# A change to a kernel

A Trainium2 kernel in raw Bass. Each change is traced through the code before it is run; then its result is given, and at the end why.

## The inputs

From the reference program:

~~~python
D_MODEL = 1024
BATCH = 1
SEQ = 512
DEPTH = 1
N_META = 16
BLOCK = 128
WINDOW = 128
HEAD_DIM = 64
A_HEADS = D_MODEL // 256
A_V_DIM = 2 * HEAD_DIM
A_WIDTH = A_HEADS * A_V_DIM
B_HEADS = D_MODEL // 128
B_KV_HEADS = max(1, B_HEADS // 4)
B_GROUP = B_HEADS // B_KV_HEADS
B_WIDTH = B_HEADS * HEAD_DIM
D_FF = -(-8 * D_MODEL // (3 * 256)) * 256
EPS = 1e-6
QA_W = A_HEADS * 2 * HEAD_DIM
KA_W = A_HEADS * 2 * HEAD_DIM
VA_W = A_WIDTH
QB_W = B_WIDTH
KB_W = B_KV_HEADS * HEAD_DIM
VB_W = B_KV_HEADS * HEAD_DIM
GATE_W = D_MODEL
PROJ_W = QA_W + KA_W + VA_W + QB_W + KB_W + VB_W + 2 * GATE_W
DEPTH_2 = 2
N_A_LAYERS = (DEPTH_2 + 1) // 2
N_C_LAYERS = DEPTH_2 // 2
D_FF_2 = 4 * D_MODEL
NEG = -1e30
CONV_WIDTH = D_MODEL // 2
CONV_GROUPS = 8
CONV_K = 3
MLA_HEADS = 8
MLA_NOPE = 64
MLA_ROPE = 32
MLA_V = 64
MLA_KV_RANK = 256
MLA_Q_RANK = 3 * MLA_KV_RANK
ROPE_THETA = 10000.0
MLA_Q_BLOCK = 128
A_IN = 3 * CONV_WIDTH + MLA_Q_RANK + MLA_KV_RANK + MLA_ROPE
NSA_HEADS = 16
def setup_inputs(seed=0):
    out = dict(first_inputs(seed))
    for name, value in second_inputs(seed + 1).items():
        if name != "x":
            out[name + "_2"] = value
    return out
def setup_inputs(seed=0):
    import zlib
    import numpy as np
    out = dict(_drawn_inputs(seed))
    spreads = {}
    factors = {'subln_gain': 3.862,
     'sink_logits': 8.0,
     'a_q_norm_2': 8.0,
     'a_kv_norm_2': 4.289,
     'c_cmp_pe_k_2': 8.0}
    for name, (base, spread) in spreads.items():
        noise = np.random.default_rng([zlib.crc32(name.encode()), seed]).standard_normal(out[name].shape)
        drawn = base * np.exp(spread * noise) if base else spread * noise
        out[name] = __import__('jax').numpy.asarray(drawn.astype(out[name].dtype))
    for name, factor in factors.items():
        out[name] = (out[name] * factor).astype(out[name].dtype)
    return out
~~~

## The kernel

This version passes the check below. Parts that the changes do not touch are left out, as marked.

~~~python
from collections import defaultdict
from contextlib import ExitStack
import numpy as np
import concourse.bass as bass
from concourse import mybir
from concourse.alu_op_type import AluOpType as ALU
ACT = mybir.ActivationFunctionType
AX = mybir.AxisListType
F32 = mybir.dt.float32
F16 = mybir.dt.float16
BF16 = mybir.dt.bfloat16
P = 128
T = 512
# ... lines 14 to 17 left out
KD = D // P
HD = 64
FF1 = 2816
KFF1 = FF1 // P
FF2 = 4096
KFF2 = FF2 // P
EPS = 1e-6
WS = 64.0
NEG = -1e30
NCMP = 31
NCP = 32
CL = 32
LINIT = 0.2
MLA_SCALE = 96.0 ** -0.5
TPU = 8
UW = TPU * P
RING = 66
RAW = 6
LOADS = 10
WR = 8
LOOK = 6
LEAD = 4
LEADS = ("qa", "ffgu", "cv", "up0a", "kvc", "up1a")
SIX = ("ffgu", "cv", "up0a", "up0b", "up1a", "up1b")
# ... lines 42 to 49 stand in the diff
RAWS = ("A21", "A22", "A11", "A12")
HELD_IN = {"A11": "A11", "A22": "A22", "A12": "A12", "S2": "A22", "S3": "A21", "S1": "A11", "S4": "A12"}
FREED_BY = {"A21": "S3", "A22": "S4", "A11": "S1", "A12": "S4"}
N_READ = 6
class Stage:
    def __init__(self, name, kind, n, k, width, o0, tau0):
        self.name, self.kind, self.n, self.k, self.width, self.o0, self.tau0 = name, kind, n, k, width, o0, tau0
        self.first_ms, self.banks = [], []
    def tile(self, j, k):
        if self.name in LEADS and j < LEAD:
            return self.tau0 + k * LEAD + j
        return self.tau0 + (j * self.k + k if self.kind == "T" else k * self.width)
    def factor(self, g, x, k):
        return self.tau0 + (len(PRODUCTS) * g + x) * self.k + k
    def last(self):
        return self.o0 + self.n - 1
class Ring:
    def __init__(self, size):
        self.size, self.at, self.held = size, 0, [-1] * size
    def place(self, n, who):
        if self.at + n > self.size:
            self.at = 0
        a = self.at
        before = max(self.held[a:a + n])
# ... lines 74 to 76 left out
class Plan:
    def __init__(self):
# ... lines 79 to 131 left out
        self.at, self.after = zip(*(hold.place(n, v) for v, n in enumerate(self.size)))
# ... lines 133 to 137 left out
        self.bank, self.before = [], []
        turn, last = 0, {}
        for s in self.order:
# ... lines 141 to 149 left out
            for j in range(s.n):
# ... lines 151 to 154 left out
                elif s.name in BANKS:
                    b = BANKS[s.name][j]
# ... lines 157 to 183 left out
    def tile(self):
# ... lines 185 to 194 left out
        self.open = self.size[-1] < TPU
# ... lines 196 to 215 left out
            self.out_ms.append(ends[x][0])
            self.out_tau.append(ends[x][1])
        self.o += N_READ
    def step(self, tau, last, close=False):
        self.tile()
        self.open = self.open and not close
        ends = not self.open
        if last or ends:
            self.ms += 1
            self.marks.add((tau, 0))
        if last:
            self.out_ms.append(self.ms)
            self.out_tau.append(tau)
            self.o += 1
        if ends:
            self.unit_ms[self.unit[tau]] = self.ms
        self.tau += 1
    def reach(self, tau, look, stop):
        now = self.unit[tau]
        v = now + 1
        while v < min(now + 1 + look, stop) and (self.after[v] < 0 or self.after[v] <= now - 2):
            v += 1
        return v
# ... lines 239 to 245 stand in the diff
     ("va", "N", NQ, KD, 4), ("vb", "N", NQ, KD, 1)]
    + [x for n in range(KD) for x in ((f"mrg_ga{n}", "T", 1, KD, 1), (f"mrg_gb{n}", "T", 1, KD, 1),
                                      (f"mrg_a{n}", "T", 1, 4, 1), (f"mrg_b{n}", "T", 1, 4, 1))]
    + [("wo", "T", KD, KD, 1), ("ffgu", "T", 2 * KFF1, KD, 1), ("ffd0", "T", 1, KFF1, 1), ("ffds", "S", 3, KFF1 // 2, 1), ("ffd7", "T", 1, KFF1, 1),
       ("cv", "T", 12, KD, 1), ("ckv", "T", 2, KD, 1), ("kr", "T", 1, KD, 1), ("cq", "T", 6, KD, 1),
       ("kn", "T", 4, 2, 1), ("qr", "T", 2, 6, 1), ("qn", "T", 4, 6, 1), ("vm", "N", NQ, 2, 4),
       ("awo", "T", KD, KD, 1), ("up0a", "T", UP_A, KD, 1)] + down(0, "a") + [("up0b", "T", KFF2 - UP_A, KD, 1)] + down(0, "b")
    + [
       ("kvc", "T", 4, KD, 1), ("ks", "T", 2, KD, 1), ("kw", "T", 2, KD, 1), ("ck1", "T", 1, CL, 1), ("q2", "T", 4, KD, 1),
       ("cv1", "T", 1, CL, 1), ("q2b", "T", 4, KD, 1), ("ck2", "T", 1, 1, 1), ("cv2", "T", 1, 1, 1), ("gt", "N", NQ, KD, 1),
       ("vv", "N", NQ, KD, 4),
       ("cwo", "T", KD, KD, 1), ("up1a", "T", UP_A, KD, 1)] + down(1, "a") + [("up1b", "T", KFF2 - UP_A, KD, 1)] + down(1, "b")
)
RHS = [("x0", 8), ("qa", 4), ("qb", 4), ("ka", 4), ("kb", 1), ("ya", 4), ("yb", 4), ("mrg", 8), ("x1", 8), ("ff", KFF1), ("xb", 8), ("conv", 4),
       ("ckv", 2), ("cq", 6), ("kr", 1), ("kn", 4), ("qr", 2), ("qn", 4), ("ymla", 4), ("p1", 8), ("h0", KFF2), ("pe", 1), ("p2", 8), ("z", 4),
       ("ks", 2), ("kw", 2), ("hid", 1), ("q2", 4), ("hid2", 1), ("q2b", 4), ("ynsa", 8), ("p3", 8), ("h1", KFF2)]
SRC = [("mrg", 8), ("ff", KFF1), ("xb", 8), ("conv", 4), ("p1", 8), ("p2", 8), ("hid", 2),
       ("p3", 8), ("out", 16)]
SQUARES = [("x0", 8), ("x1", 8), ("x2", 8), ("xb", 8), ("ckv", 2), ("cq", 6), ("ma", 8), ("p1", 8),
           ("mb", 8), ("p2", 8), ("mc", 8), ("p3", 8), ("md", 8)]
DIRECT = ("x2", "ma", "mb", "mc", "md")
AHEAD = {"x2": 8, "ma": 2, "mb": 4, "mc": 2, "md": 8}
HALVED = tuple(AHEAD)
# ... lines 269 to 274 left out
PL = Plan()
# ... lines 276 to 364 left out
        return t if t is not None and t.kind.name in ("diff", "win") else None
# ... lines 366 to 379 left out
def make_rings():
    nat, turn, free = {}, {}, {}
    for name, r in RUNS.items():
        own = {"nat": 0, "turn": 0}
        last = {}
        def place(table, key, done, which):
# ... lines 386 to 392 left out
            last[b] = done
# ... lines 394 to 427 left out
def const_columns():
    p = np.arange(P)
    c = np.arange(3 * P)
    parts = []
    def put(name, a):
        a = np.asarray(a, np.float32).reshape(P, -1)
        at = sum(x.shape[1] for x in parts)
        CONST[name] = (at, at + a.shape[1])
        parts.append(a)
# ... lines 437 to 447 left out
    keep_to = sum(x.shape[1] for x in parts)
# ... lines 449 to 464 left out
    return np.ascontiguousarray(np.concatenate(parts, axis=1)), keep_to
# ... lines 466 to 472 left out
def aux_rows():
# ... lines 474 to 508 left out
    return np.ascontiguousarray(np.concatenate([a.reshape(HD, -1) for a in out.values()], axis=1))
# ... lines 510 to 520 left out
def splits(s, j):
    return 1 if s.name in LEADS and j < LEAD else 2 if s.kind == "S" else s.k // TPU + 1
def build_program(nc, x_in, stream, consts, params, aux, out):
    ctx = ExitStack()
    with ctx:
# ... lines 526 to 615 left out
        hp, m_at = pair(0, [UP_A // 2, 4 * T])
# ... lines 617 to 703 left out
        pS = ctx.enter_context(nc.psum_tensor("pS", [P, 4, 512], F32))
# ... lines 705 to 714 left out
        lo_split = sem("lo_split")
        half_hi = sem("half_hi")
        half_lo = sem("half_lo")
        mm_done = sem("mm_done")
        evicted = sem("evicted")
# ... lines 720 to 781 left out
        first_copied = sem("first_copied")
# ... lines 783 to 789 left out
        S = PL.st
# ... lines 791 to 793 left out
        def out_bank(o):
            b = PL.bank[o]
            return pS[:, b, :] if b < 4 else (pT, pO)[b - 4][:, 0, :]
# ... lines 797 to 821 left out
        def out_to(m, n):
            return X[:, n, 0:T] if m == "x2" else m_view(m, n)
# ... lines 824 to 889 left out
        def _(pe):
            unit = [-1]
            def weights(tau, n=1):
                u = PL.unit[tau]
                if tau < TPU // 2:
# ... lines 895 to 903 left out
            def out_T(s, j, rhs, n_cols=T, meta=None, rhs_wait=None, inside=None):
                o = s.o0 + j
                bank_free(o)
                ps = out_bank(o)[:, 0:n_cols]
# ... lines 908 to 926 left out
            def out_halves(s, m, rhs):
# ... lines 928 to 931 left out
                for half, ps in enumerate((pT[:, 0, 0:HT], out_bank(o)[:, HT:T])):
# ... lines 933 to 961 left out
                    out_halves(s, m, rhs)
                    halved_norm(m)
                else:
                    out_T(s, KD - 1, rhs, inside=lambda: early_sum(m))
                    direct_norm(m)
            def product(s, g, x, ops, copies, k0, k1):
                name, b, op = PRODUCTS[x]
                free = s.banks[g][b]
                if name == "A12":
                    pe.wait_ge(first_copied, copies + g + 1)
                elif k0 == 0 and free >= 0:
                    pe.wait_ge(evicted, free + 1)
                ps = (pS[:, b, 0:HT] if b < 4 else (pT, pO)[b - 4][:, 0, 0:HT])
                a = slice(op * HT, op * HT + HT)
                for k in range(k0, k1):
                    tau = s.factor(g, x, k)
                    wh, wl = weights(tau)
                    oh, ol = ops[0][:, k, a], ops[1][:, k, a]
                    pe.matmul(ps, wh, oh, start=k == 0 and name != "A12", stop=False, skip_group_check=True)
                    pe.matmul(ps, wh, ol, start=False, stop=False, skip_group_check=True)
                    mm = pe.matmul(ps, wl, oh, start=False, stop=k == s.k - 1, skip_group_check=True)
                if k1 == s.k:
                    mm.then_inc(mm_done, 1)
# ... lines 985 to 1006 stand in the diff
                if k % 2 == 0:
                    pe.wait_ge(rhs_ready, r + k + 1)
                tile_T(s, 0, rhs, k, k + 1)
            def tile_T(s, j, rhs, k0, k1):
                o = s.o0 + j
                if k0 == 0:
                    bank_free(o)
                for k in range(k0, k1):
                    tau = s.tile(j, k)
                    wh, wl = weights(tau)
                    pe.matmul(out_bank(o), wh, rhs(0, k), start=k == 0, stop=False)
                    pe.matmul(out_bank(o), wh, rhs(1, k), start=False, stop=False)
                    mm = pe.matmul(out_bank(o), wl, rhs(0, k), start=False, stop=k == s.k - 1)
                    if (tau, 0) in PL.marks:
                        mm.then_inc(mm_done, 1)
            def out_N(s, lhs, meta=None):
                for t in range(NQ):
                    tile_N(s, lhs, t, 0, s.k, meta if t == 0 else None)
            def tile_N(s, lhs, t, k0, k1, meta=None):
                w = s.width * P
                if k0 == 0:
                    bank_free(s.o0 + t)
                a = slice(t * P, (t + 1) * P)
                ps = out_bank(s.o0 + t)[:, a if s.name == "gt" else slice(0, w)]
# ... lines 1031 to 1046 left out
            def lead(s, name, then):
                r = PL.r[name]
                for k in range(s.k):
                    pe.wait_ge(rhs_hi, r + k + 1)
                    for j in range(LEAD):
# ... lines 1052 to 1055 left out
                        ps = out_bank(o)
# ... lines 1057 to 1059 left out
                    for j in range(LEAD):
                        tau = s.tile(j, k)
                        wh, wl = weights(tau)
                        mm = pe.matmul(out_bank(s.o0 + j), wh, xa[1][:, k, 0:T], start=False, stop=k == s.k - 1)
# ... lines 1064 to 1225 left out
            def rest_mla(x):
                if x in (0, 2, 3):
                    tile_T(S["qn"], 3, of(cqs), (0, 0, 2, 4)[x], (2, 2, 4, 6)[x])
# ... lines 1229 to 1298 left out
            down([S["ffd0"], S["ffds"], S["ffd7"]], ffh, PL.r["ff"], 0, "x2")
# ... lines 1300 to 1317 left out
            pe.wait_ge(rhs_ready, PL.r["ckv"] + 2)
            for j in range(2):
                out_T(S["kn"], j, of(cks))
            norm_sum("cq")
            for j in range(2, 4):
                out_T(S["kn"], j, of(cks))
            norm_spread("cq")
            out_T(S["qr"], 0, of(cqs), rhs_wait=PL.r["cq"])
            out_T(S["qr"], 1, of(cqs))
            out_T(S["qn"], 0, of(cqs))
            rope(1, S["qr"].o0)
            rope(2, S["qr"].o0 + 1)
            for j in range(1, 3):
                out_T(S["qn"], j, of(cqs))
            pe.wait_ge(zeroed, ZERO_MLA)
            pe.wait_ge(rope_laid, 16 * 8)
            pe.wait_ge(evicted, S["qn"].o0 + 1)
            attention(RUNS["mla"], rest_mla)
            pe.wait_ge(rhs_ready, PL.r["p1"])
            for j in range(KD - 1):
                out_T(S["awo"], j, of(mx))
            out_last(S["awo"], "ma", of(mx))
            def mlp(lay, p_in, h, m):
# ... lines 1341 to 1347 stand in the diff
            mlp(0, "p1", "h0", "mb")
            lead(S["kvc"], "p2", "ks")
            for j in range(2):
                out_T(S["kw"], j, xr)
            pe.wait_ge(rhs_ready, PL.r["ks"])
            for c, (name, queries) in enumerate((("ck1", "q2"), ("cv1", "q2b"))):
                s = S[name]
                bank_free(s.o0)
                ps = out_bank(s.o0)[:, 0:3 * NCMP].rearrange("p (a n) -> p a n", a=3)
                for k in range(CL):
                    tau = s.tile(0, k)
                    wh, wl = weights(tau)
                    at = k % 16 * 32 + k // 16
                    rh, rl = (z[q][:, 2 * c:2 * c + 3, at:at + NCMP] for q in range(2))
                    f, l = k == 0, k == CL - 1
                    pe.matmul(ps, wh, rh, start=f, stop=False)
                    pe.matmul(ps, wh, rl, start=False, stop=False)
                    mm = pe.matmul(ps, wl, rh, start=False, stop=l)
                    if (tau, 0) in PL.marks:
                        mm.then_inc(mm_done, 1)
                for j in range(4):
                    out_T(S[queries], j, xr)
            out_T(S["ck2"], 0, lambda q, k: hid[q][:, 0, 0:2 * NCMP], n_cols=2 * NCMP, rhs_wait=PL.r["hid"])
            s = S["cv2"]
            bank_free(s.o0)
            pe.wait_ge(rhs_ready, PL.r["hid2"] + 1)
            wh, wl = weights(s.tau0)
            for a in range(2):
                ps = out_bank(s.o0)[0:NCMP, a * P:(a + 1) * P]
# ... lines 1377 to 1393 left out
        def _(act):
            n_hi = [0]
            stop = [whole_units("mrg_ga0")]
            def split_hi(tau_last, look=LOOK, most=WR):
# ... lines 1398 to 1402 left out
                        to += 1
                while n_hi[0] < min(to, max(now + 1, most)):
                    v = n_hi[0]
                    u = PL.raw[v]
                    to_, from_ = w_hi[:, held(v)], w_raw[:, loaded(u)]
                    if PL.after[v] >= 0:
                        act.wait_ge(mm_done, PL.unit_ms[PL.after[v]])
                    if v in first_sums:
                        act.wait_ge(pool_summed, first_sums[v] + 1)
                    elif sum_of(v) is None:
                        act.wait_ge(raw_loaded[u % LOADS], 16 * (u // LOADS + 1))
                    else:
                        act.wait_ge(summed, sum_of(v) + 1)
                    if v == 0:
                        act.activation(to_[:, 0:UW // 2], from_[:, 0:UW // 2], ACT.Copy, scale=WS).then_inc(half_hi, 1)
                        act.activation(to_[:, UW // 2:UW], from_[:, UW // 2:UW], ACT.Copy, scale=WS).then_inc(hi_split, 1)
                    else:
                        act.activation(to_, from_, ACT.Copy, scale=WS).then_inc(hi_split, 1)
                    n_hi[0] += 1
            def first_copy(s, g, copies, f):
                ms, tau = s.first_ms[g]
                split_hi(tau, look=0)
                act.wait_ge(evicted, s.o0 + (N_READ * (g - 1) + 2 if g else 0))
# ... lines 1426 to 1434 stand in the diff
                for g in range(s.n):
                    first_copy(s, g, copies, f)
                    for x in (0, 1, 3, 5):
                        out_of(s, N_READ * g + x)
                    if m is not None:
                        act.wait_ge(evicted, s.o0 + N_READ * g + N_READ)
                        for n in (2 * g + 1, 2 * g + 2):
                            square(PL.q[m] + n, out_to(m, n))
                    if g == 0 and m == "mb":
                        act.wait_ge(bias_laid, 1)
                        hi(PL.r["pe"], z[0][:, 2, :], src[:, 1, :])
                if m is not None:
                    halved_norm(parts[2], m)
            def pair_hi(r, dst, made):
                hi(r, dst[0][:, 0:2 * T], src[:, :, :].rearrange("p a b -> p (a b)"))
                act.wait_ge(tokens_mixed, made)
                hi(r + 1, dst[0][:, 2 * T:4 * T], sums)
            def out_of(s, j=0):
                split_hi(PL.out_tau[s.o0 + j], most=splits(s, j))
            def hi(r, dst, a, scale=1.0):
                act.activation(dst, a, ACT.Identity, scale=scale).then_inc(rhs_hi, 1)
            def hi_parts(name, dst):
                for n, (a, j) in enumerate(dst):
# ... lines 1458 to 1464 left out
            def norm_copy(name, after_mm=True, meta=False, to=None):
# ... lines 1466 to 1473 left out
                f = 1.0 / WS if after_mm else 1.0
# ... lines 1475 to 1484 left out
            def halved_norm(s, m):
# ... lines 1486 to 1489 left out
                if m in ("x2", "mb", "md"):
                    act.wait_ge(half_taken, n)
                    act.activation(square_at(q)[:, 0:HT], out_to(m, KD - 1)[:, 0:HT], ACT.Square).then_inc(half_squared, 1)
                else:
                    act.wait_ge(half_done, n)
                    act.activation(square_at(q)[:, 0:HT], pT[:, 0, 0:HT], ACT.Square, scale=1.0 / WS).then_inc(half_squared, 1)
# ... lines 1496 to 1500 left out
                if m in ("x2", "mb", "md"):
                    act.wait_ge(evicted, o + 1)
                    act.activation(square_at(q)[:, HT:T], out_to(m, KD - 1)[:, HT:T], ACT.Square).then_inc(squared, 1)
                else:
                    act.wait_ge(mm_done, PL.out_ms[o])
                    act.activation(square_at(q)[:, HT:T], out_bank(o)[:, HT:T], ACT.Square, scale=1.0 / WS).then_inc(squared, 1)
# ... lines 1507 to 1647 left out
            for n in range(KD):
# ... lines 1649 to 1656 left out
                hi(PL.r["mrg"] + n, mg[0][:, n, :], src[:, n % 2, :], 0.5 / WS)
# ... lines 1658 to 1672 left out
            down([S["ffd0"], S["ffds"], S["ffd7"]], 0, 0.5 / WS, "x2")
# ... lines 1674 to 1712 left out
                    for n in range(KD - 1):
                        out_of(s, n)
                        act.wait_ge(evicted, s.o0 + n + 1)
                        square(PL.q[m] + n, m_view(m, n))
                    halved_norm(s, m)
                if p_name is None:
                    return
                for n in range(KD):
                    act.wait_ge(computed, PL.s[p_name] + n + 1)
                    hi(PL.r[p_name] + n, xa[0][:, n, 0:T], X[:, n, 0:T], pcol(g_in, n))
                    square(PL.q[p_name] + n, X[:, n, 0:T])
            def up_part(s, lay, r, n0):
                for n in range(s.n):
                    x = n0 + n
                    out_of(s, n)
                    act.wait_ge(evicted, s.o0 + n + 1)
                    if x >= 2:
                        act.wait_ge(rhs_ready, r + x - x % 2 - 1)
                    act.activation(src[:, n % 2, :], tmp[:, n % 2, :], ACT.Square, scale=1.0 / WS).then_inc(hidden, 1)
                    if n % 2:
                        act.wait_ge(hidden, KFF2 * lay + x + 1)
                        pair_hi(r + x - 1, [a[:, n // 2, :] for a in hp], KFF1 // 2 + KFF2 // 2 * lay + x // 2 + 1)
            def mlp(lay, p_in, h, m):
# ... lines 1736 to 1742 stand in the diff
            mlp(0, "p1", "h0", "mb")
            post_norm(None, "mb", "g_pre1", "p2")
            norm_copy("p2")
            for j in range(4):
                out_of(S["kvc"], j)
                act.wait_ge(evicted, S["kvc"].o0 + j + 1)
                hi(PL.r["z"] + j, z_row(0, j), by_place(src[:, j % 2, :]))
            for j in range(2):
                head_parts("ks", j, lambda half: k1h[:, 0, group_of(4 * j, half), :])
            for j in range(2):
                head_parts("kw", j, lambda half: k1h[:, 1, group_of(4 * j, half), :])
            for c, (name, queries, h) in enumerate((("ck1", "q2", "hid"), ("cv1", "q2b", "hid2"))):
                out_of(S[name], 0)
                act.wait_ge(tanh_in, 1 + c + 1)
                act.activation(tmp[:, 2, 0:2 * NCMP], tmp[:, 2, 0:2 * NCMP], ACT.Tanh,
                               scale=0.7978845608028654).then_inc(act_out, 1)
                act.wait_ge(computed, PL.s["hid"] + c + 1)
                hi(PL.r[h], hid[0][:, c, 0:2 * NCMP], src[:, c, 0:2 * NCMP], 0.5)
                for j in range(4):
                    head_parts(queries, j, lambda half: q1h[:, 8 * c + 2 * j + half, :])
            out_of(S["ck2"], 0)
            out_of(S["cv2"], 0)
            for j in range(NQ):
                out_of(S["gt"], j)
            for t in range(NQ):
# ... lines 1768 to 1777 left out
        def _(dve):
# ... lines 1779 to 1791 left out
            def split_lo(tau_last, look=LOOK, most=WR):
                now, most = PL.unit[tau_last], n_lo[0] + most
                to = PL.reach(tau_last, look, stop[0]) if look else now + 1
                while n_lo[0] < min(to, max(now + 1, most)):
# ... lines 1796 to 1800 left out
                    if v == 0:
                        a = UW // 2
                        dve.wait_ge(half_hi, 1)
                        dve.scalar_tensor_tensor(out=lo_[:, 0:a], in0=from_[:, 0:a], scalar=WS, in1=hi_[:, 0:a],
                                                 op0=ALU.mult, op1=ALU.subtract).then_inc(half_lo, 1)
                    dve.wait_ge(hi_split, v + 1)
                    dve.scalar_tensor_tensor(out=lo_[:, a:], in0=from_[:, a:], scalar=WS, in1=hi_[:, a:],
# ... lines 1808 to 1826 left out
            def out_of(s, j=0):
                o = s.o0 + j
                split_lo(PL.out_tau[o], most=splits(s, j))
                dve.wait_ge(mm_done, PL.out_ms[o])
                return out_bank(o)
# ... lines 1832 to 1844 left out
            def norm_rstd(name, n=D, meta=False, to=None):
# ... lines 1846 to 1859 left out
                if meta:
                    link(dve.tensor_scalar(rn[0:M, NQ:NQ + 1], rt[0:M, 1, NQ:NQ + 1], 1.0 / WS, None, ALU.mult))
                if to is not None:
                    link(dve.tensor_scalar(to[:, 0:NQ], rt[:, 1, 0:NQ], 1.0 / WS, None, ALU.mult))
            def norm_done(name):
                rs_unit[0] = 1.0
                if name in LOGS:
                    rs_unit[0] = 1.0 / WS
# ... lines 1868 to 2245 left out
            for n in range(KD):
# ... lines 2247 to 2256 left out
                lo(PL.r["mrg"] + n, mg[1][:, n, :], src[:, n % 2, :], mg[0][:, n, :], 0.5 / WS)
# ... lines 2258 to 2261 left out
            for n in range(KD + 1):
                if n < KD:
                    residual(S["wo"], n, 1.0 / WS)
# ... lines 2265 to 2280 left out
            def pair_lo(p, name, dst, at=None):
                r, x = PL.r[name] + 2 * p, p if at is None else at
                lo(r, dst[1][:, x, 0:2 * T], src[:, :, :].rearrange("p a b -> p (a b)"), dst[0][:, x, 0:2 * T])
                lo(r + 1, dst[1][:, x, 2 * T:4 * T], sums, dst[0][:, x, 2 * T:4 * T])
            s = S["ffgu"]
            for n in range(KFF1):
                evict(s, 2 * n, tmp[:, 0, :])
                if n and n % 2 == 0:
                    pair_lo(n // 2 - 1, "ff", ffh)
                if n:
                    dve.wait_ge(computed, PL.s["ff"] + n)
                evict(s, 2 * n + 1, tmp[:, 2, :])
                dve.wait_ge(act_out, 17 + n + 1)
                link(dve.scalar_tensor_tensor(out=tmp[:, 3, :], in0=tmp[:, 1, :], scalar=1.0, in1=tmp[:, 0, :],
                                              op0=ALU.add, op1=ALU.mult))
                sync()
                dve.tensor_tensor(src[:, n % 2, :], tmp[:, 3, :], tmp[:, 2, :], ALU.mult).then_inc(computed, 1)
                if n % 2:
                    dve.wait_ge(computed, PL.s["ff"] + n + 1)
                    mix_tokens()
            pair_lo(KFF1 // 2 - 1, "ff", ffh)
            def taken_to(m, dst, ps, f, to_add):
                if to_add:
                    return dve.scalar_tensor_tensor(out=dst, in0=ps, scalar=f, in1=dst, op0=ALU.mult, op1=ALU.add)
# ... lines 2305 to 2311 stand in the diff
                out_of(s, N_READ * g + 1)
                dve.wait_ge(first_copied, copies + g + 1)
                dve.scalar_tensor_tensor(out=yc, in0=b, scalar=f, in1=x1c, op0=ALU.mult, op1=ALU.subtract).then_inc(evicted, 1)
                dve.wait_ge(evicted, o + 2)
                dve.scalar_tensor_tensor(out=zc[:, 0:HT], in0=e, scalar=f, in1=yc, op0=ALU.mult, op1=ALU.add).then_inc(evicted, 1)
                out_of(s, N_READ * g + 3)
                dve.scalar_tensor_tensor(out=zc[:, HT:T], in0=d, scalar=-f, in1=yc, op0=ALU.mult, op1=ALU.add).then_inc(evicted, 1)
                dve.wait_ge(evicted, o + 4)
                if to_add:
                    link(dve.tensor_tensor(low, low, zc, ALU.add))
                    link(dve.tensor_tensor(top[:, HT:T], top[:, HT:T], zc[:, HT:T], ALU.subtract))
                    sync()
                dve.scalar_tensor_tensor(out=in_two(low), in0=twice(c), scalar=-f, in1=in_two(low if to_add else zc), op0=ALU.mult,
                                         op1=ALU.add).then_inc(evicted, 1)
                out_of(s, N_READ * g + 5)
                if to_add:
                    taken_to(m, top[:, HT:T], pO[:, 0, 0:HT], f, True).then_inc(evicted, 1)
                else:
                    dve.scalar_tensor_tensor(out=top[:, HT:T], in0=pO[:, 0, 0:HT], scalar=f, in1=zc[:, HT:T], op0=ALU.mult,
# ... lines 2331 to 2339 stand in the diff
                    if squares:
                        for n in (0,) if g == 0 else (2 * g - 1, 2 * g):
                            add_square(m, n)
                    if g == 0 and m == "mb" and squares:
                        lay_bias()
                if not squares:
                    return
                s = parts[2]
                for n in (KD - 3, KD - 2):
                    add_square(m, n)
                split_lo(PL.out_tau[s.o0], look=0)
                dve.wait_ge(half_done, HALVED.index(m) + 1)
                taken_to(m, out_to(m, KD - 1)[:, 0:HT], pT[:, 0, 0:HT], f, to_add).then_inc(half_taken, 1)
            parts = [S["ffd0"], S["ffds"], S["ffd7"]]
            down(parts, "x2", 0, 0.5 / WS, True, True)
            s, i = S["ffd7"], HALVED.index("x2") + 1
            dve.wait_ge(half_rs, i)
            for n in range(AHEAD["x2"]):
                if n == AMONG["x2"]:
                    formed(s, 0)
                    ps = out_bank(s.o0)
                    dve.scalar_tensor_tensor(out=X[:, KD - 1, HT:T], in0=ps[:, HT:T], scalar=0.5 / WS, in1=X[:, KD - 1, HT:T],
                                             op0=ALU.mult, op1=ALU.add).then_inc(evicted, 1)
                    split_lo(PL.out_tau[s.o0], most=splits(s, 0))
# ... lines 2364 to 2435 left out
            def post_norm(s, m, g_post, next_, g_in=None):
                def taken(n):
                    dve.tensor_scalar(m_view(m, n), out_bank(s.o0 + n), 1.0 / WS, None, ALU.mult).then_inc(evicted, 1)
                ahead = AHEAD.get(m, 0)
                if m in HALVED:
                    o, i = s.last(), HALVED.index(m) + 1
                    if s.n == KD:
# ... lines 2443 to 2450 left out
                        dve.tensor_scalar(m_view(m, KD - 1)[:, 0:HT], pT[:, 0, 0:HT], 1.0 / WS, None, ALU.mult).then_inc(half_taken, 1)
                    dve.wait_ge(half_rs, i)
                    def second_half():
# ... lines 2454 to 2456 left out
                        taken_to(m, m_view(m, KD - 1)[:, HT:T], out_bank(o)[:, HT:T], 1.0 / WS, s.n < KD).then_inc(evicted, 1)
# ... lines 2458 to 2483 left out
                    if n and g_in is not None:
                        lo(PL.r[next_] + n - 1, xa[1][:, n - 1, 0:T], X[:, n - 1, 0:T], xa[0][:, n - 1, 0:T], pcol(g_in, n - 1))
                    if n < KD:
                        sync()
                        dve.tensor_tensor(X[:, n, a], X[:, n, a], tmp[:, n % 2, a], ALU.add).then_inc(computed, 1)
                    if g_in is not None and 3 <= n < KD - 1:
                        add_square(next_, n - 3)
                for n in range(KD - 4, KD if g_in is not None else 0):
                    add_square(next_, n)
            def up_part(s, lay, h, n0):
                def rest(p):
                    dve.wait_ge(hidden, KFF2 * lay + 2 * p + 2)
                    mix_tokens()
                    pair_lo(p, h, hp, p % (UP_A // 2))
                for n in range(s.n):
                    ps = out_of(s, n)
                    if n >= 2:
                        dve.wait_ge(hidden, KFF2 * lay + n0 + n - 1)
                    dve.scalar_tensor_tensor(out=tmp[:, n % 2, :], in0=ps, scalar=0.0, in1=rs[:, 0:T], op0=ALU.max,
                                             op1=ALU.mult).then_inc(evicted, 1)
                    if n and n % 2 == 0:
                        rest((n0 + n) // 2 - 1)
                rest((n0 + s.n) // 2 - 1)
# ... lines 2507 to 2513 stand in the diff
                dve.wait_ge(rhs_ready, last_lo[0])
                link(dve.memset(src[:, 1, :], 0.0))
                sync()
                places = src[:, 1, :].rearrange("p (r n) -> p r n", r=16)
                for c in range(2):
                    ins = dve.tensor_copy(places[:, :, 30 * c:30 * c + 2], pcol("pe", c * CL, CL).rearrange("p (s r) -> p r s", s=2))
                    if c == 0:
                        link(ins)
                ins.then_inc(bias_laid, 1)
                sync()
                dve.wait_ge(bias_laid, 1)
                lo(PL.r["pe"], z[1][:, 2, :], src[:, 1, :], z[0][:, 2, :])
            post_norm(S["awo"], "ma", "g_post0", "p1", "g_mpre0")
            mlp(0, "p1", "h0", "mb")
            post_norm(S["dn0b7"], "mb", "g_mpost0", "p2", "g_pre1")
            norm("p2", to=rn)
            for j in range(5):
                if j < 4:
                    dve.wait_ge(rhs_ready, last_lo[0])
                    evict(S["kvc"], j, src[:, j % 2, :])
                if j:
                    moved(S["kvc"], j - 1)
                    lo(PL.r["z"] + j - 1, z_row(1, j - 1), by_place(src[:, (j - 1) % 2, :]), z_row(0, j - 1))
            key_parts("ks", 0)
            key_parts("kw", 1)
            nc2 = 2 * NCMP
            for c, (name, queries, h) in enumerate((("ck1", "q2", "hid"), ("cv1", "q2b", "hid2"))):
                ps = out_of(S[name], 0)
                at, b = (0, nc2) if c == 0 else (NCMP, NCMP - 1)
                link(dve.tensor_scalar(cst[:, c:c + 1], ps[:, b:b + 1], 1.0 / WS, None, ALU.mult))
                sync()
                dve.tensor_scalar(tmp[:, 0, 0:nc2], ps[:, at:at + nc2], 1.0 / WS, cst[:, c:c + 1], ALU.mult,
# ... lines 2546 to 2566 left out
            link(dve.tensor_scalar(tmp[:, 0, 0:nc2], ps[:, 0:nc2], 1.0 / WS, None, ALU.mult))
# ... lines 2568 to 2582 left out
            for gp in range(2):
                for blk in range(4):
                    g = 2 * gp + blk % 2
                    ins = dve.tensor_scalar(vcz[blk * NCP:blk * NCP + NCMP, 2 * gp + blk // 2, blk % 2 * HD:(blk % 2 + 1) * HD],
                                            ps[0:NCMP, g * HD:(g + 1) * HD], 1.0 / WS, None, ALU.mult)
# ... lines 2588 to 2673 left out
def pack_stream(i):
# ... lines 2675 to 2686 left out
    down = {"ffd": i["w_ff_down"][0]}
# ... lines 2688 to 2696 left out
    s["awo"] = i["a_w_out_2"][0]
    cw = i["c_w_in_2"][0]
    q2 = cw[:, :1024].reshape(D, 2, 2, 4, HD).transpose(0, 1, 3, 2, 4).reshape(D, 1024)
    s["q2"], s["q2b"] = q2[:, :512], q2[:, 512:]
    kc, vc, ks, vs, kw, vw = (cw[:, 1024 + 256 * n:1280 + 256 * n] for n in range(6))
    s["kvc"], s["ks"], s["kw"] = np.concatenate([kc, vc], 1), ks, kw
    s["vv"] = np.concatenate([vs, vw], 1)
    gt = cw[:, 2560:].reshape(D, 3, 16)
    gt = np.stack([gt[:, (1, 2, 0), nsa_head(j, half)] for j in range(N_YC) for half in range(2)], 1).reshape(D, 48)
    s["gt"] = np.concatenate([gt, np.zeros((D, 80), np.float32)], 1)
    def twice(w):
        b = np.zeros(w.shape[:-2] + (P, P), np.float32)
        b[..., :64, :64] = w
        b[..., 64:, 64:] = w
        return b.reshape(-1, P)
    s["ck1"], s["cv1"] = twice(i["c_cmp_w1_k_2"][0]), twice(i["c_cmp_w1_v_2"][0])
    s["ck2"], s["cv2"] = twice(i["c_cmp_w2_k_2"][0]), twice(i["c_cmp_w2_v_2"][0])
    cwo = i["c_w_out_2"][0].reshape(16, HD, D)
    s["cwo"] = np.concatenate([cwo[nsa_head(j, half)] for j in range(N_YC) for half in range(2)], 0)
    for lay in range(2):
        s[f"up{lay}a"], s[f"up{lay}b"] = i["mlp_w1_2"][lay][:, :UP_A * P], i["mlp_w1_2"][lay][:, UP_A * P:]
        down[f"dn{lay}a"], down[f"dn{lay}b"] = i["mlp_w2_2"][lay][:UP_A * P], i["mlp_w2_2"][lay][UP_A * P:]
    tiles = np.zeros((PL.raw_col[-1], P, P), np.float32)
# ... lines 2720 to 2726 stand in the diff
            at = PL.raw_col[PL.raw[PL.unit[st.tau0]] - RAWS.index("A11")]
            w = s[st.name].reshape(st.k, 2, P, st.n, 2, P)
            parts = {"A21": w[:, 1, :, :, 1], "A22": w[:, 0, :, :, 1], "A11": w[:, 1, :, :, 0], "A12": w[:, 0, :, :, 0]}
            w = np.stack([parts[x] for x in RAWS]).transpose(3, 0, 1, 2, 4)
            tiles[at:at + 4 * st.n * st.k] = w.reshape(-1, P, P)
            continue
        n = st.n if st.kind == "T" else st.width
        w = s[st.name].reshape(st.k, P, n, P)
        if st.name in LEADS:
            lead = w[:, :, :LEAD].transpose(0, 2, 1, 3).reshape(-1, P, P)
            w = np.concatenate([lead, w[:, :, LEAD:].transpose(2, 0, 1, 3).reshape(-1, P, P)], 0)
        else:
            w = w.transpose(2, 0, 1, 3) if st.kind == "T" else w.transpose(0, 2, 1, 3)
        tiles[at:at + n * st.k] = w.reshape(-1, P, P)
    return np.ascontiguousarray(tiles.transpose(1, 0, 2)).reshape(P, -1)
def pack_params(i):
    def cols(g):
        return np.asarray(g, np.float32).reshape(-1, P).T
    def rows(g):
        return np.broadcast_to(np.asarray(g, np.float32).reshape(1, -1), (P, np.size(g)))
    def dup(pe):
        return np.concatenate([pe.T, pe.T], 0)
    parts = {"g_mix": cols(i["norm_mix"]), "g_ffn": cols(i["norm_ffn"]), "g_fin": cols(i["norm_final"]),
# ... lines 2750 to 2752 left out
             "lam": rows(np.concatenate([i["lambda_q1"], i["lambda_k1"], i["lambda_q2"], i["lambda_k2"]], 0)),
             "pe": np.concatenate([dup(i["c_cmp_pe_k_2"][0]), dup(i["c_cmp_pe_v_2"][0])], 1)}
    for lay in range(2):
        parts[f"g_pre{lay}"], parts[f"g_post{lay}"] = cols(i["norm_mix_pre_2"][lay]), cols(i["norm_mix_post_2"][lay])
        parts[f"g_mpre{lay}"], parts[f"g_mpost{lay}"] = cols(i["norm_mlp_pre_2"][lay]), cols(i["norm_mlp_post_2"][lay])
    return np.ascontiguousarray(np.concatenate([parts[n] for n in PARAM], 1))
def kernel(**inputs):
# ... lines 2760 to 2762 left out
    xt = np.concatenate([i["x"][0], i["meta_tokens"]], 0).T.reshape(KD, P, TM).transpose(1, 0, 2)
# ... lines 2764 to 2773 left out
~~~

## The check

Each version is built for the chip and then run in the instruction-level simulator with its race detector on. The run must end, and the outputs must be finite and agree with the reference within bounds. A version can fail by a data race, a semaphore race, a deadlock, NaN or inf, wrong values, a read of memory that it has not written, or a refusal by the build. The simulator fills memory that was never written with NaN and refuses most reads of bytes that still belong to an earlier tile.

## Change 1, to the kernel above

~~~diff
--- before.py
+++ after.py
@@ -42,8 +42,9 @@
 SPARE = ("ks", "qb")
 HOME = {"ck2": 4, "cv2": 5}
 INSIDE = {"va": 0, "vb": NQ, "vm": 0, "vv": 0}
-BANKS = {"ffd0": (5,), "dn0a0": (5, 3), "dn1a0": (5, 3), "dn0b0": (5,), "dn1b0": (5,)}
+BANKS = {"ffd0": (5,), "dn0b0": (5,), "dn1b0": (5,)}
 CLOSED = ("ffd7", "up0a", "up1a")
+HELD_BACK = 3
 UP_A = 16
 B21, B22, B11, B12, T3, T1, T2, T4 = range(8)
 PRODUCTS = (("A11", 0, B11), ("A22", 4, T4), ("S2", 1, T2), ("A12", 0, B21), ("S3", 2, T3), ("S1", 3, T1), ("S4", 5, B22))
@@ -239,7 +240,7 @@
 def down(lay, part):
     k = UP_A if part == "a" else KFF2 - UP_A
     if part == "a":
-        return [(f"dn{lay}a0", "T", 2, k, 1), (f"dn{lay}as", "S", 3, k // 2, 1)]
+        return [(f"dn{lay}as", "S", 4, k // 2, 1)]
     return [(f"dn{lay}b0", "T", 1, k, 1), (f"dn{lay}bs", "S", 3, k // 2, 1), (f"dn{lay}b7", "T", 1, k, 1)]
 STAGES = (
     [("qa", "T", 4, KD, 1), ("qb", "T", 4, KD, 1), ("ka", "T", 4, KD, 1), ("kb", "T", 1, KD, 1),
@@ -985,22 +986,24 @@
             def by_pairs(ops):
                 return lambda q, k: ops[q][:, k // 2, k % 2 * T:k % 2 * T + T]
             def down(parts, ops, r, copies, m=None):
-                s, n = parts[0], parts[0].k
-                for k in range(n - 2):
-                    out_pair(s, by_pairs(ops), k, r)
+                s, g0, n = parts[0], parts[1], 2 * parts[1].k
                 if m is None:
-                    tile_T(s, 1, by_pairs(ops), 0, TPU - 1)
+                    for x in range(HELD_BACK):
+                        if x == 0:
+                            pe.wait_ge(rhs_ready, r + n - 2)
+                        product(g0, 0, x, ops, copies, 0, n // 2 - 1)
                 else:
-                    product(parts[1], 0, 0, ops, copies, 0, n // 2 - 1)
-                for k in range(n - 2, n):
-                    out_pair(s, by_pairs(ops), k, r)
-                if m is None:
-                    tile_T(s, 1, by_pairs(ops), TPU - 1, n)
-                for g in range(parts[1].n):
+                    for k in range(n - 2):
+                        out_pair(s, by_pairs(ops), k, r)
+                    product(g0, 0, 0, ops, copies, 0, n // 2 - 1)
+                    for k in range(n - 2, n):
+                        out_pair(s, by_pairs(ops), k, r)
+                done = HELD_BACK if m is None else 1
+                for g in range(g0.n):
                     for x in range(len(PRODUCTS)):
-                        if g == 0 and x == 1:
-                            pe.wait_ge(rhs_ready, r + n)
-                        product(parts[1], g, x, ops, copies, n // 2 - 1 if m is not None and g == 0 and x == 0 else 0, n // 2)
+                        if g == 0 and x < 2:
+                            pe.wait_ge(rhs_ready, r + n - 1 + x)
+                        product(g0, g, x, ops, copies, n // 2 - 1 if g == 0 and x < done else 0, n // 2)
                 if m is not None:
                     out_last(parts[2], m, by_pairs(ops))
             def out_pair(s, rhs, k, r):
@@ -1341,7 +1344,7 @@
                 lead(S[f"up{lay}a"], p_in, f"up{lay}a")
                 for j in range(LEAD + 2, UP_A):
                     out_T(S[f"up{lay}a"], j, xr)
-                down([S[f"dn{lay}a{n}"] for n in "0s"], hp, PL.r[h], 3 + 6 * lay)
+                down([None, S[f"dn{lay}as"]], hp, PL.r[h], 3 + 6 * lay)
                 for j in range(KFF2 - UP_A):
                     out_T(S[f"up{lay}b"], j, xr)
                 down([S[f"dn{lay}b{n}"] for n in "0s7"], hp, PL.r[h] + UP_A, 6 + 6 * lay, m)
@@ -1426,9 +1429,8 @@
                 act.wait_ge(mm_done, ms)
                 act.activation(x1c, pS[:, 0, 0:HT], ACT.Copy, scale=f).then_inc(first_copied, 1)
             def down(parts, copies, f, m=None):
-                for j in range(parts[0].n):
-                    out_of(parts[0], j)
                 if m is not None:
+                    out_of(parts[0])
                     act.wait_ge(evicted, parts[0].o0 + 1)
                     square(PL.q[m], out_to(m, 0))
                 s = parts[1]
@@ -1736,7 +1738,7 @@
                 norm_copy(p_in)
                 r = PL.r[h]
                 up_part(S[f"up{lay}a"], lay, r, 0)
-                down([S[f"dn{lay}a{n}"] for n in "0s"], 3 + 6 * lay, 1.0 / WS)
+                down([None, S[f"dn{lay}as"]], 3 + 6 * lay, 1.0 / WS)
                 up_part(S[f"up{lay}b"], lay, r, UP_A)
                 down([S[f"dn{lay}b{n}"] for n in "0s7"], 6 + 6 * lay, 1.0 / WS, m)
             post_norm(S["awo"], "ma", "g_mpre0", "p1")
@@ -2305,7 +2307,8 @@
                 return dve.tensor_scalar(dst, ps, f, None, ALU.mult)
             def strassen(s, g, m, copies, f, to_add):
                 o = s.o0 + N_READ * g
-                top, low = out_to(m, 2 * g + 1), out_to(m, 2 * g + 2)
+                n = 2 * g + (s.n < 4)
+                top, low = out_to(m, n), out_to(m, n + 1)
                 a, b, c, d, e = (pS[:, 0, 0:HT], pS[:, 1, 0:HT], pS[:, 2, 0:HT], pS[:, 3, 0:HT], pT[:, 0, 0:HT])
                 out_of(s, N_READ * g)
                 taken_to(m, top[:, 0:HT], a, f, to_add).then_inc(evicted, 1)
@@ -2331,9 +2334,9 @@
                                              op1=ALU.subtract).then_inc(evicted, 1)
             def down(parts, m, copies, f, to_add, squares=False):
                 s = parts[0]
-                for j in range(s.n):
-                    out_of(s, j)
-                    taken_to(m, out_to(m, (0, KD - 1)[j]), out_bank(s.o0 + j), f, to_add).then_inc(evicted, 1)
+                if s is not None:
+                    out_of(s)
+                    taken_to(m, out_to(m, 0), out_bank(s.o0), f, to_add).then_inc(evicted, 1)
                 s = parts[1]
                 for g in range(s.n):
                     strassen(s, g, m, copies, f, to_add)
@@ -2507,7 +2510,7 @@
             def mlp(lay, p_in, h, m):
                 norm(p_in)
                 up_part(S[f"up{lay}a"], lay, h, 0)
-                down([S[f"dn{lay}a{n}"] for n in "0s"], m, 3 + 6 * lay, 1.0 / WS, False)
+                down([None, S[f"dn{lay}as"]], m, 3 + 6 * lay, 1.0 / WS, False)
                 up_part(S[f"up{lay}b"], lay, h, UP_A)
                 down([S[f"dn{lay}b{n}"] for n in "0s7"], m, 6 + 6 * lay, 1.0 / WS, True, True)
             def lay_bias():
@@ -2720,7 +2723,7 @@
     for name, w in down.items():
         s[name + "0"], s[name + "7"], s[name + "s"] = w[:, :P], w[:, 7 * P:], w[:, P:7 * P]
         if name[-1] == "a":
-            s[name + "0"] = np.concatenate([w[:, :P], w[:, 7 * P:]], 1)
+            s[name + "s"] = w
     for st in PL.order:
         at = PL.raw_col[PL.raw[PL.unit[st.tau0]]] + PL.off[st.tau0]
         if st.kind == "S":
~~~

### Trace

1. Hunks in order.
- Constants: `BANKS` loses `dn0a0` and `dn1a0`; new `HELD_BACK = 3`.
- Stage list: part "a" becomes one "S" stage with n = 4, k = 8, in place of a two-tile "T" stage plus an "S" stage with n = 3.
- PE `down`: for m None, products 0..2 of group 0 run over k 0..6 first, in banks 0, 4 and 1; the `rhs_ready` waits are rearranged.
- PE, ACT and DVE `mlp`: `parts` becomes `[None, S["dn{lay}as"]]`. `copies` remains `3 + 6 * lay` for "a" and `6 + 6 * lay` for "b".
- ACT `down`: `out_of(parts[0])` only with m.
- DVE `strassen`: row index `n = 2 * g + (s.n < 4)`; DVE `down` skips a None stage.
- Packing: the "s" weights of an "a" part are the whole w.

2. Shapes and packing. For "a", `w.reshape(st.k, 2, P, st.n, 2, P)` is (8, 2, 128, 4, 2, 128), which is 2048 by 1024. w is `mlp_w2_2[lay][:2048]`, with 1024 columns, so it fits. The target slice is 4·4·8 = 128 tiles.
Output rows: s.n = 4 gives n = 0, 2, 4, 6 and pairs (0,1), (2,3), (4,5), (6,7). For n = 3 the pairs are (1,2), (3,4), (5,6), as before. All eight rows are initialised by "a" before "b" adds to them: `dn0b0` to row 0, the pairs to 1..6, `dn0b7` to row 7. Closed.

3. Do the held-back products read right-hand sides too early? n = 2·8 = 16. Each pair p gives two `rhs_ready` increments through `pair_lo`, so pair p is complete at r + 2p + 2. The held products read k = 0..6, complete at r + 14, and `pe.wait_ge(rhs_ready, r + n - 2)` waits for that.
At k = 7, A11 uses B11 (op 2), inside the first 2T columns, written by the first `lo` of the pair: r + 15, matched by `r + n - 1 + x` at x = 0. A22 uses T4, in the sums half: r + 16, matched at x = 1. Later products follow on the same queue. Closed.
In the m branch, product 0 over k 0..6 follows `out_pair` up to k = 13, whose even wait at k = 12 is r + 13. That reaches the B11 half of pair 6; the sums half is not read by A11. The final waits are r + 15 and r + 16. Closed.

4. Is a product started in one bank and finished after others harmful? A11, A22 and S2 use banks 0, 4 and 1, each its own accumulation group. The Trainium skill says `first_mm` clears bits only in its own bank, so interleaving three banks keeps the sums. `start` is set at k == 0 only, `stop` at k == 7, and `mm_done` is incremented only when `k1 == s.k`, in the order 0, 1, 2. Closed.

5. Can holding back deadlock? PE needs the weight units of three products before it completes product 0. ACT's `first_copy` splits with `look=0`, reaching product 0's unit, then waits on `mm_done`. Products 1 and 2 must have been split earlier. The last `out_of` of `up_part` uses LOOK = 6 and `most` = 8//8+1 = 2 per output, each output being eight tiles, so the split runs ahead towards about six units, subject in `reach` to `self.after[v] <= now - 2`. The ring holds 66 tiles, about eight units of eight, so the next three units normally fit. The exact placement is in left-out lines of `Plan`; no printed line shows a cycle. This remains a modest risk.

6. `evicted` counts. DVE makes six increments per group in `strassen`: a, yc, zc low, zc high, c and the last top. `N_READ = 6`, and the plan advances `self.o += N_READ` per group. Four groups give 24, without the two of the removed T stage. ACT waits `evicted` on `s.o0 + ...`, from the plan. Closed for printed lines.

7. `first_copied` is not taken from the plan. Its increment is ACT's `act.activation(x1c, pS[:, 0, 0:HT], ACT.Copy, scale=f).then_inc(first_copied, 1)`, once per group of every S stage. PE waits `pe.wait_ge(first_copied, copies + g + 1)` before A12; DVE waits `dve.wait_ge(first_copied, copies + g + 1)` before reading `x1c`. Does each base equal the number of earlier copies?
- ffds: base 0, three groups, count 3 afterwards.
- dn0as: base 3, waits 4, 5, 6, 7; four groups, count 7 afterwards. Right.
- dn0bs: base 6, waits 7, 8, 9; the count at entry is already 7. The right waits would be 8, 9, 10.
- dn1as: base 9, count at entry 10; one short.
- dn1bs: base 12, count at entry 14; two short.
Before the change, with three groups each, the bases 3, 6, 9, 12 were exact.

8. Consequence at dn0bs, group 0. PE issues A11 into bank 0, then A22 into 4, S2 into 1, then A12 into bank 0 again with `start=k == 0 and name != "A12"`, accumulating on A11. The wait before A12 is `first_copied >= 7`, already met by the fourth group of dn0as. The `elif` that would wait for an eviction is skipped for A12. ACT meanwhile waits for `mm_done` of A11 and reads `pS[:, 0, 0:HT]`. PE's A12 writes those same bytes with nothing requiring the copy to be complete.

9. Might another wait order them by accident? A12's weights need a `hi_split` from ACT. If that split were after the copy on ACT's queue, it would order the two. But `out_of(parts[0])` for dn0b0 looks six units past its last unit: A11, A22, S2 and A12 are the next four, so lookahead is meant to split A12 beforehand, ring space permitting. Even where it did not, group 1 (wait 8, met by group 0's copy), group 2 and all of layer 1 have the same gap, and dn1bs is two short.

10. DVE has a second stale wait. After `out_of(s, N_READ * g + 1)` it waits only for the stale count, then reads `in1=x1c`. The `mm_done` wait in that `out_of` supplies PE's completion of products, not ACT's write of `x1c`. In dn0bs group 0 the wait is 7, already met, so this wait does not order the read of `x1c` behind ACT's write. The weight splits do not guard this one after the copy either, since A12 no longer waits for it.

11. Is it a semaphore race instead? All increments of `first_copied` come from one engine in order; the threshold is simply too low. No wait hangs, since counts only exceed what is asked. The unordered accesses are to bank 0 (PE write against ACT read, also a bank collision in the Trainium skill's terms) and to `x1c` (ACT write against DVE read).

12. Weighing: shapes, rows, `rhs_ready` and banks hold; step 5 leaves a small chance of a hang first. The stale bases of `first_copied` follow from printed lines and recur in three stages. The race detector should report a data race, first expected in dn0bs; wrong values would be the symptom without it.

Verdict before the run: it fails with a data race (chance of passing: 4 in 100).

### Result

The version failed with a data race.

~~~text
PsumBankConflict: PSUM bank conflict (core 0): PE WRITE(pS) and the earlier Activation READ(pS) both use PSUM bank 0, partitions 0-31, and nothing orders them: the earlier instruction is Activation instruction #809 and engine PE is only synchronized with Activation instructions through #805.
Prior Instruction I-15464 : ACT Activation wait:S[mm_done]>=278 out=[dt.float32@tmp_set+1024:[[2048, 128], [1, 256]]] in=[dt.float32@pS_set:[[2048, 128], [1, 256]], 0, 0.015625, 0] func=ActivationFunctionType.Copy  update:S[first_copied]++1
Current Instruction I-8036 :  PE Matmult wait:S[lo_split]>=223 out=[dt.float32@pS_set:[[2048, 128], [1, 256]]] in=[dt.float16@arena_set:[[45056, 128], [1, 256]], dt.float16@w_hi_set+5120:[[8448, 128], [1, 128]]] start_tensor_calc=False stop_tensor_calc=False tile_size=(128, 128) tile_position=(0, 0) 
~~~

## Trying a fix

Steps 7 and 8 found this: Activation #809 is the copy that increments `first_copied`; the PE write is A12 in bank 0, with PE synchronized only through #805. The bases must become 3, 7, 10, 14 on all three engines; DVE's wait before its `x1c` read (step 10) has the same stale base.

~~~diff
--- before.py
+++ after.py
@@ -1345,8 +1345,8 @@
                 for j in range(LEAD + 2, UP_A):
                     out_T(S[f"up{lay}a"], j, xr)
-                down([None, S[f"dn{lay}as"]], hp, PL.r[h], 3 + 6 * lay)
+                down([None, S[f"dn{lay}as"]], hp, PL.r[h], 3 + 7 * lay)
                 for j in range(KFF2 - UP_A):
                     out_T(S[f"up{lay}b"], j, xr)
-                down([S[f"dn{lay}b{n}"] for n in "0s7"], hp, PL.r[h] + UP_A, 6 + 6 * lay, m)
+                down([S[f"dn{lay}b{n}"] for n in "0s7"], hp, PL.r[h] + UP_A, 7 + 7 * lay, m)
             mlp(0, "p1", "h0", "mb")
             lead(S["kvc"], "p2", "ks")
@@ -1739,7 +1739,7 @@
                 r = PL.r[h]
                 up_part(S[f"up{lay}a"], lay, r, 0)
-                down([None, S[f"dn{lay}as"]], 3 + 6 * lay, 1.0 / WS)
+                down([None, S[f"dn{lay}as"]], 3 + 7 * lay, 1.0 / WS)
                 up_part(S[f"up{lay}b"], lay, r, UP_A)
-                down([S[f"dn{lay}b{n}"] for n in "0s7"], 6 + 6 * lay, 1.0 / WS, m)
+                down([S[f"dn{lay}b{n}"] for n in "0s7"], 7 + 7 * lay, 1.0 / WS, m)
             post_norm(S["awo"], "ma", "g_mpre0", "p1")
             mlp(0, "p1", "h0", "mb")
@@ -2511,7 +2511,7 @@
                 norm(p_in)
                 up_part(S[f"up{lay}a"], lay, h, 0)
-                down([None, S[f"dn{lay}as"]], m, 3 + 6 * lay, 1.0 / WS, False)
+                down([None, S[f"dn{lay}as"]], m, 3 + 7 * lay, 1.0 / WS, False)
                 up_part(S[f"up{lay}b"], lay, h, UP_A)
-                down([S[f"dn{lay}b{n}"] for n in "0s7"], m, 6 + 6 * lay, 1.0 / WS, True, True)
+                down([S[f"dn{lay}b{n}"] for n in "0s7"], m, 7 + 7 * lay, 1.0 / WS, True, True)
             def lay_bias():
                 dve.wait_ge(rhs_ready, last_lo[0])
~~~

Each wait now asks for exactly the copy of its own group: 4 to 7, 8 to 10, 11 to 14 and 15 to 17. This orders A12 behind the bank 0 read and DVE behind the write of `x1c`. The thresholds rise, but ACT's copy needs only A11, its weight split and earlier evictions, so no cycle is apparent. A second fault hidden in layer 1, or a tight ring there, is the remaining risk; passing is likely. Chance of passing: 88 in 100.

The patched version passed the check.

The run confirms that the rebased waits leave no fault in the simulator; the patched version was not run on a chip. The patch cures the fault and gives up nothing of the change, since each wait asks for its own group's copy. The first try's "on all three engines" is too wide: the printed ACT `first_copy` never uses `copies`, so the two ACT edits only keep the numbers alike. The DVE edits were not tested alone.

## Why change 1 failed

The deciding rule is the code's count: a wait on a cumulative semaphore orders an access behind its own event only if its base is at least the increments made before. Three groups in every S stage made 3, 6, 9 and 12 exact before the change. The Trainium skill's PSUM page says a TensorE write beside a ScalarE read in one bank and quadrant at once raises an error and can give the reader wrong data.

The trace in hindsight. The verdict was right, and steps 7 and 8 decided it. Step 10's remark that "The weight splits do not guard this one" is unproven for DVE: `split_lo` waits on `hi_split`, which could order DVE after the copy, and the message names only PE against ACT. Step 11's listing of `x1c` among the unordered accesses is unproven for the same reason. Steps 5 and 9, and the try's remark that no cycle is apparent, rested on left-out lines of `Plan` for what the lookahead reaches; the patched version keeps the held-back products and passes, so the doubt about deadlock is settled for the simulator.

To carry over. When a change alters how many groups a stage runs, recount every hand-written base of a cumulative semaphore in all later stages and on every engine that waits on it: a base left too low lets the wait pass early without hanging.
